# A change to a kernel

A Trainium2 kernel in Tile. Each change is traced through the code before it is run; then its result is given, and at the end why.

## The inputs

From the reference program:

~~~python
D_MODEL = 2048
BATCH = 1
SEQ = 256
DEPTH = 2
N_MIXERS = 2
N_MLA_LAYERS = (DEPTH + 1) // 2
N_GDN_LAYERS = DEPTH // 2
RMS_EPS = 1e-6
MLA_HEADS = 16
MLA_Q_RANK = 512
MLA_KV_RANK = 512
MLA_NOPE_DIM = 128
MLA_ROPE_DIM = 64
MLA_V_DIM = 128
MLA_QK_DIM = MLA_NOPE_DIM + MLA_ROPE_DIM
MLA_IN_DIM = MLA_Q_RANK + MLA_KV_RANK + MLA_ROPE_DIM
ROPE_THETA = 10000.0
Q_BLOCK = 128
GDN_QK_HEADS = 16
GDN_V_HEADS = 32
GDN_HEAD_DIM_K = 128
GDN_HEAD_DIM_V = 128
GDN_KEY_DIM = GDN_QK_HEADS * GDN_HEAD_DIM_K
GDN_VALUE_DIM = GDN_V_HEADS * GDN_HEAD_DIM_V
GDN_CONV_DIM = 2 * GDN_KEY_DIM + GDN_VALUE_DIM
GDN_IN_DIM = GDN_CONV_DIM + GDN_VALUE_DIM + 2 * GDN_V_HEADS
GDN_CONV = 4
GDN_CHUNK = 64
D_FF = 5632
FFN_CONV = 3
kernel_name = "hybrid_mla_gdn_convffn"
_drawn_inputs = setup_inputs
def setup_inputs(seed: int = 0) -> dict:
    key = jax.random.key(seed)
    ks = iter(jax.random.split(key, 32))
    def nrm(shape, scale):
        return jax.random.normal(next(ks), shape, jnp.float32) * scale
    def gain(shape):
        return 1.0 + nrm(shape, 0.02)
    D = D_MODEL
    x = jax.random.normal(next(ks), (BATCH, SEQ, D), jnp.float32)
    offs = jax.random.randint(next(ks), (BATCH, 1), 0, 1024, dtype=jnp.int32)
    positions = (jnp.arange(SEQ, dtype=jnp.int32)[None, :] + offs).astype(jnp.int32)
    nm, ng = N_MLA_LAYERS, N_GDN_LAYERS
    A = jax.random.uniform(next(ks), (ng, GDN_V_HEADS), jnp.float32, 1.0, 16.0)
    dt = jnp.exp(jax.random.uniform(next(ks), (ng, GDN_V_HEADS), jnp.float32,
                                    math.log(1e-3), math.log(0.1)))
    return {
        "x": x,
        "positions": positions,
        "mla_norm": gain((nm, D)),
        "mla_w_in": nrm((nm, D, MLA_IN_DIM), D ** -0.5),
        "mla_q_norm": gain((nm, MLA_Q_RANK)),
        "mla_kv_norm": gain((nm, MLA_KV_RANK)),
        "mla_w_uq": nrm((nm, MLA_Q_RANK, MLA_HEADS * MLA_QK_DIM), MLA_Q_RANK ** -0.5),
        "mla_w_ukv": nrm((nm, MLA_KV_RANK, MLA_HEADS * (MLA_NOPE_DIM + MLA_V_DIM)), MLA_KV_RANK ** -0.5),
        "mla_w_o": nrm((nm, MLA_HEADS * MLA_V_DIM, D), (MLA_HEADS * MLA_V_DIM) ** -0.5),
        "gdn_norm": gain((ng, D)),
        "gdn_w_in": nrm((ng, D, GDN_IN_DIM), D ** -0.5),
        "gdn_conv_w": nrm((ng, GDN_CONV, GDN_CONV_DIM), GDN_CONV ** -0.5),
        "gdn_a_log": jnp.log(A),
        "gdn_dt_bias": dt + jnp.log(-jnp.expm1(-dt)),
        "gdn_out_norm": gain((ng, GDN_HEAD_DIM_V)),
        "gdn_w_o": nrm((ng, GDN_VALUE_DIM, D), GDN_VALUE_DIM ** -0.5),
        "ffn_norm": gain((DEPTH, D)),
        "ffn_w_up": nrm((DEPTH, D, 2 * D_FF), D ** -0.5),
        "ffn_conv_w": nrm((DEPTH, FFN_CONV, 2 * D_FF), FFN_CONV ** -0.5),
        "ffn_conv_b": nrm((DEPTH, 2 * D_FF), 0.01),
        "ffn_w_down": nrm((DEPTH, D_FF, D), D_FF ** -0.5),
        "final_norm": gain((D,)),
    }
def setup_inputs(seed=0):
    import zlib
    import numpy as np
    out = dict(_drawn_inputs(seed))
    spreads = {}
    factors = {'mla_norm': 6.275,
     'mla_q_norm': 8.0,
     'mla_kv_norm': 7.813,
     'gdn_norm': 3.553,
     'gdn_out_norm': 19.327,
     'ffn_conv_b': 32.911,
     'final_norm': 7.635,
     'ffn_norm': 8.0}
    for name, (base, spread) in spreads.items():
        noise = np.random.default_rng([zlib.crc32(name.encode()), seed]).standard_normal(out[name].shape)
        drawn = base * np.exp(spread * noise) if base else spread * noise
        out[name] = __import__('jax').numpy.asarray(drawn.astype(out[name].dtype))
    for name, factor in factors.items():
        out[name] = (out[name] * factor).astype(out[name].dtype)
    return out
~~~

## The kernel

This version passes the check below. Parts that the changes do not touch are left out, as marked.

~~~python
import math
import numpy as np
import concourse.bacc as _bacc
import concourse.bass as bass
import concourse.tile as tile
from concourse import mybir
from concourse.bass_utils import run_bass_kernel_spmd
F32 = mybir.dt.float32
F32R = mybir.dt.float32r
I32 = mybir.dt.int32
AF = mybir.ActivationFunctionType
ALU = mybir.AluOpType
E = mybir.EngineType
ENGINES = {E.PE, E.Activation, E.DVE, E.Pool, E.SP}
AX = mybir.AxisListType
PSUM = bass.MemoryType.PSUM
DRAM = bass.MemoryType.DRAM
P = 128
T = 256
D = 2048
KD = D // P
EPS = 1e-6
MLA_H = 16
RANK = 512
NOPE = 128
ROPE = 64
QK = NOPE + ROPE
THETA = 10000.0
QKH = 16
VH = 32
KEY = 2048
VAL = 4096
CONV_DIM = 2 * KEY + VAL
DFF = 5632
NFT = 2 * DFF // P
NEG = -3.0e38
WB = 4
ORDER = "q0 v0 q1 z0 v1 q2 z1 v2 q3 o0 z2 v3 o1 q4 z3 v4 o2 q5 z4 v5 q6 o3 z5 q7 v6 o4 z6 v7 o5 z7 o6 o7"
V_MLA = 0
V_GDN = V_MLA + 16
V_FFN = V_GDN + 16
V_FIN = V_FFN + 32
V_QN = V_FIN + 16
V_KVN = V_QN + 4
V_ON = V_KVN + 4
V_FCW = V_ON + 1
V_FCB = V_FCW + 2 * 3 * NFT
V_GCW = V_FCB + 2 * NFT
V_ALOG = V_GCW + 4 * (CONV_DIM // P)
V_DTB = V_ALOG + 1
NV = V_DTB + 1
C_ID = 0
C_TRI = 128
C_REST = 256
C_CMASK = 384
C_FREQ = 512
C_SIGN = 513
C_AB = 514
NCONST = 515
def shape_consts():
    c = np.zeros((P, NCONST), np.float32)
    i = np.arange(P)
    c[:, C_ID:C_ID + P] = np.eye(P)
    c[:, C_TRI:C_TRI + P] = i[:, None] <= i[None, :]
    c[:, C_REST:C_REST + P] = i[:, None] > i[None, :]
    c[:, C_CMASK:C_CMASK + P] = np.where(i[None, :] <= i[:, None], 0.0, NEG)
    f = THETA ** (-np.arange(0, ROPE, 2, dtype=np.float64) / ROPE)
    c[:, C_FREQ] = f.astype(np.float32)[i % 32]
    c[:, C_SIGN] = np.where((i // 32) % 2 == 0, -1.0, 1.0)
    c[:, C_AB] = np.where(i < 96, -1.0, 1.0)
    return c
def bc(ap, pos, n):
    a = ap.unsqueeze(pos)
    s = list(a.shape)
    s[pos] = n
    return a.broadcast_to(s)
class Flow:
    def __init__(self, trunk):
        self.t = trunk
        self.steps, self.tasks, self.events = [], [], set()
        self.now = 0
        self.used = {"acc": 0, "m": 0}
    def step(self, load, products, opens=False, needs=None):
        self.steps.append([load, products, opens, needs, None])
    def banks(self, n):
        while self.used["m"] + n > 4:
            yield 1
        self.used["m"] += n
    def release(self, n, of="m"):
        self.used[of] -= n
    def mark(self, *e):
        self.events.add(e)
    def until(self, *e):
        while e not in self.events:
            yield 1
    def spawn(self, gen, wait=1):
        self.tasks.append([self.now + wait, gen])
    def run_tasks(self):
        for task in list(self.tasks):
            if task[0] <= self.now:
                r = next(task[1], None)
                if r is None:
                    self.tasks.remove(task)
                else:
                    task[0] = self.now + r
# ... lines 106 to 125 left out
class Trunk:
    def __init__(self, tc, d, pools):
        self.tc, self.nc, self.d = tc, tc.nc, d
        self.cp, self.wp, self.hp, self.sp, self.acc, self.mp, self.dp = pools
        self.uid = 0
    def n(self, s):
        self.uid += 1
        return f"{s}_{self.uid}"
    def misc(self):
        return self.mp.tile([P, 512], F32, tag="m", name=self.n("m"))
    def setup(self):
        nc, cp = self.nc, self.cp
        self.const = cp.tile([P, NCONST], F32, name="const")
        self.vec = cp.tile([P, NV], F32, name="vec")
        self.h = [self.hp.tile([P, 4, T], F32, name=f"h{g}", tag=f"h{g}") for g in range(4)]
# ... lines 141 to 147 left out
        for nm, v in (("d", 1.0 / D), ("r", 1.0 / RANK)):
            t = cp.tile([P, P], F32, name=f"ones_{nm}")
# ... lines 150 to 152 left out
        for i, v in enumerate((EPS,)):
            t = cp.tile([P, 1], F32, name=f"eps{i}")
            nc.gpsimd.memset(t, v)
            self.eps[v] = t
        t = cp.tile([P, 1], F32, name="warm")
        nc.scalar.activation(t, self.eps[EPS], AF.Identity)
        self.x2 = [self.hp.tile([P, 4, 2, T], F32R, name=f"x2{g}", tag=f"x2{g}") for g in range(4)]
    def weights(self, src, shape, views=None, split=None):
        return self.split(self.load(src, shape), split or shape, views)
    def load(self, src, shape):
        raw = self.wp.tile([P] + shape, F32, tag="raw", name=self.n("raw"), bufs=5)
        for part, sv in (src if isinstance(src, list) else [(slice(None), src)]):
            self.nc.sync.dma_start(raw[:, :, part], sv)
        return raw
    def split(self, raw, shape, views=None):
        nc = self.nc
        wh = self.wp.tile([P] + shape, F32R, tag="wh", name=self.n("wh"), bufs=WB)
        wl = self.wp.tile([P] + shape, F32R, tag="wl", name=self.n("wl"), bufs=WB)
        for dst, of in views or ((lambda t: t, lambda t: t),):
            nc.scalar.activation(dst(wh), of(raw), AF.Copy)
            nc.vector.tensor_tensor(dst(wl), of(raw), dst(wh).bitcast(F32), ALU.subtract)
        return wh, wl
    def chunk(self, w, r0, c0, nk=2, cols=512, views=None):
        return self.weights(w[r0:r0 + nk * P, c0:c0 + cols].rearrange("(k p) m -> p k m", p=P), [nk, cols], views)
    def mm3(self, ps, ws, xs, start, stop):
        wh, wl = ws
        xh, xl = xs
        mm = self.nc.tensor.matmul
        mm(ps, wh, xh, start=start, stop=False, skip_group_check=True)
        mm(ps, wh, xl, start=False, stop=False, skip_group_check=True)
        mm(ps, wl, xh, start=False, stop=stop, skip_group_check=True)
    def banks(self):
        return [self.acc.tile([P, 512], F32, tag="acc", name=self.n("acc")) for _ in range(2)]
    def columns(self, ps, wt, k0, first, last, xs, nk=2):
        wh, wl = wt
        for k in range(nk):
            xh, xl = xs(k0 + k)
            for n in range(4):
                c = slice(n * P, n * P + P)
                self.mm3(ps[n // 2][:, (n % 2) * T:(n % 2) * T + T],
                         (wh[:, k, c], wl[:, k, c]), (xh, xl),
                         first and k == 0 and n % 2 == 0, last and k == nk - 1)
    def wide(self, w, r0, c0, nk, x2, ps=None, last=True):
        mm = self.nc.tensor.matmul
        first = ps is None
        if first:
            ps = [(self.acc if n % 2 else self.mp).tile([P, 512], F32, tag="acc" if n % 2 else "m",
# ... lines 200 to 211 left out
    def x_of(self, k):
        x = self.x2[k // 4][:, k % 4]
        return x[:, 0, :], x[:, 1, :]
    def group_d(self, w, c0, before=None):
        ps = self.banks()
        self.rows(ps, w, 0, c0, KD, self.x_of, before=before)
        return ps
    def rows(self, ps, w, r0, c0, nk, xs, first=True, last=True, before=None):
        for k in range(0, nk, 2):
            if before:
                before(k)
            self.columns(ps, self.chunk(w, r0 + k * P, c0), k, first and k == 0, last and k == nk - 2, xs)
    def norm_begin(self):
        self.sq = self.sp.tile([P, T], F32, tag="sqacc", name=self.n("sqacc"))
    def split_scaled(self, hi, lo, src, w0, tiles):
        nc = self.nc
        for n in tiles:
            nc.scalar.activation(hi[:, n, :], src[:, n, :], AF.Identity, scale=self.vec[:, w0 + n:w0 + n + 1])
        for n in tiles:
            nc.vector.scalar_tensor_tensor(lo[:, n, :], src[:, n, :], self.vec[:, w0 + n:w0 + n + 1],
                                           hi[:, n, :].bitcast(F32), ALU.mult, ALU.subtract)
    def sumsq(self, dst, src, first):
        nc = self.nc
        s = self.sp.tile([P, 4, T], F32, tag="sq4", name=self.n("sq4"))
        nc.gpsimd.tensor_tensor(s, src, src, ALU.mult)
        nc.gpsimd.tensor_tensor(s[:, 0:2, :], s[:, 0:2, :], s[:, 2:4, :], ALU.add)
        if first:
            nc.gpsimd.tensor_tensor(dst, s[:, 0, :], s[:, 1, :], ALU.add)
        else:
            nc.gpsimd.tensor_tensor(s[:, 0, :], s[:, 0, :], s[:, 1, :], ALU.add)
            nc.gpsimd.tensor_tensor(dst, dst, s[:, 0, :], ALU.add)
    def norm_group(self, g, w0):
        self.split_scaled(self.x2[g][:, :, 0, :], self.x2[g][:, :, 1, :], self.h[g], w0 + 4 * g, range(4))
        self.sumsq(self.sq, self.h[g], g == 0)
    def rsqrt(self, dst, sq, ones, eps):
        n = sq.free_size()
        ps = self.misc()
        self.nc.tensor.matmul(ps[:, :n], self.ones[ones], sq, start=True, stop=True)
        self.nc.scalar.activation(dst, ps[:, :n], AF.Sqrt, bias=self.eps[eps])
        self.nc.vector.reciprocal(dst, dst)
    def norm_end(self):
        if self.sq is None:
            return
        self.rstd = self.sp.tile([P, T], F32, tag="rstd", name=self.n("rstd"), bufs=2)
        self.rsqrt(self.rstd, self.sq, "d", EPS)
        self.sq = None
    def residual(self, g, ps):
        for b in range(2):
            hv = self.h[g][:, 2 * b:2 * b + 2, :]
            self.nc.vector.tensor_tensor(hv, ps[b].rearrange("p (n t) -> p n t", t=T), hv, ALU.add)
    def rope_tables(self, pool):
        nc, c = self.nc, self.const
        pi = self.sp.tile([P, T], I32, tag="ropet", name="pos_i", bufs=2)
        nc.gpsimd.dma_start(pi, self.d["positions"].broadcast_to([P, T]))
        a = self.sp.tile([P, T], F32, tag="ropes", name="ang", bufs=2)
        k = self.sp.tile([P, T], F32, tag="ropet", name="angk", bufs=2)
# ... lines 268 to 281 left out
        self.cos = pool.tile([P, T], F32, name="cos")
        self.sin = pool.tile([P, T], F32, name="sin")
# ... lines 284 to 289 left out
    def rope(self, dst, x):
        nc = self.nc
        s = self.sp.tile([P, T], F32, tag="ropes", name=self.n("ropes"), bufs=2)
        t = self.sp.tile([P, T], F32, tag="ropet", name=self.n("ropet"), bufs=2)
        for a, b in ((0, 1), (1, 0), (2, 3), (3, 2)):
            nc.scalar.activation(s[32 * a:32 * a + 32, :], x[32 * b:32 * b + 32, :], AF.Copy)
        nc.vector.tensor_tensor(t, x, self.cos, ALU.mult)
        nc.gpsimd.tensor_tensor(s, s, self.sin, ALU.mult)
        nc.gpsimd.tensor_tensor(dst, t, s, ALU.add)
    def latent(self, ps, w0, nm):
        nc = self.nc
        c = self.mla.tile([P, 4, T], F32, tag="lat", name=f"lat_{nm}")
        hi = self.mla.tile([P, 4, T], F32R, name=f"lath_{nm}")
        lo = self.mla.tile([P, 4, T], F32R, name=f"latl_{nm}")
# ... lines 304 to 306 left out
        s = self.mla.tile([P, T], F32, tag="latsq", name=self.n("latsq"))
        self.sumsq(s, c, True)
        r = self.mla.tile([P, T], F32, tag="latr", name=self.n("latr"))
# ... lines 310 to 318 left out
        ps = self.banks()
# ... lines 320 to 330 left out
        ps = self.banks()
# ... lines 332 to 347 left out
    def attention(self, b):
# ... lines 349 to 352 left out
        scale = QK ** -0.5
        mask = self.const[:, C_CMASK:C_CMASK + P]
        s0 = self.mla.tile([P, 4, P], F32, tag="s0", name=f"s0_{b}")
        s1 = self.mla.tile([P, 4, T], F32, tag="s1", name=f"s1_{b}")
        def score(dst, hh, qs, ke):
            mm(dst, qn[:, hh, qs], kn[:, hh, 0:ke], start=True, stop=False)
            mm(dst, qr[:, hh // 2, qs], kr[:, hh % 2, 0:ke], start=False, stop=True)
        ps = self.misc()
# ... lines 361 to 370 left out
        st = self.mla.tile([P, 2, 4], F32, tag="smax", name=f"smax_{b}")
        z = self.mla.tile([P, 2, 4], F32, tag="ssum", name=f"ssum_{b}")
# ... lines 373 to 380 left out
        pt = self.mla.tile([P, 4, 3, P], F32, tag="pt", name=f"pt_{b}")
        for j, src in enumerate((s0, s1[:, :, 0:P], s1[:, :, P:T])):
# ... lines 383 to 386 left out
        oh = self.mla.tile([P, 4, T], F32R, tag="oh", name=f"oh_{b}", bufs=2)
        ol = self.mla.tile([P, 4, T], F32R, tag="ol", name=f"ol_{b}", bufs=2)
# ... lines 389 to 399 left out
    def mla_out(self, b, o, final):
        for g in range(4):
            ps = self.banks()
            self.rows(ps, self.d["mla_w_o"], b * 512, g * 512, 4, o)
            self.residual(g, ps)
            if final is not None:
                self.norm_group(g, final)
    def mla_layer(self, pool):
# ... lines 408 to 410 left out
        def arrive(k):
            g, n = k // 4, k % 4
            self.load_x(g, n)
            self.split_scaled(self.x2[g][:, :, 0, :], self.x2[g][:, :, 1, :], self.h[g], V_MLA + 4 * g, range(n, n + 2))
            if n == 2:
                self.sumsq(self.sq, self.h[g], g == 0)
# ... lines 417 to 424 left out
        ps = self.misc()
# ... lines 426 to 431 left out
        krx = pool.tile([P, T], F32, name="krx")
        krr = pool.tile([P, T], F32, name="krr")
        self.kr = pool.tile([P, 2, T], F32, name="kr")
# ... lines 435 to 439 left out
        for nm, shape in (("qn", [4, T]), ("qr", [2, T]), ("kn", [4, T]), ("v", [2, 4, P])):
            setattr(self, nm, [pool.tile([P] + shape, F32, name=f"{nm}{i}") for i in range(2)])
        def heads(b):
            for pr in range(2):
                self.mla_q(b, pr)
            for pr in range(2):
                self.mla_kv(b, pr)
# ... lines 447 to 456 left out
    def ffn_conv(self, layer, ps, tile0):
        nc = self.nc
        u = self.ffn.tile([P, 4, T + 2], F32, tag="u", name=self.n("u"), bufs=2)
        self.norm_end()
        c = self.ffn.tile([P, 4, T], F32, tag="conv", name=self.n("conv"), bufs=4)
# ... lines 462 to 473 left out
    def ffn_pair(self, layer, j):
        nc = self.nc
        w = self.d["ffn_w_up"][layer]
        x2 = lambda k: self.x2[k // 4][:, k % 4]
        g = self.ffn_conv(layer, self.wide(w, 0, j * 512, KD, x2), 4 * j)
        nc.scalar.activation(g, g, AF.Silu)
        u = self.ffn_conv(layer, self.wide(w, 0, DFF + j * 512, KD, x2), DFF // P + 4 * j)
        nc.vector.tensor_tensor(u, u, g, ALU.mult)
        a = self.ffn.tile([P, 4, 2, T], F32R, tag="a", name=self.n("a"), bufs=6)
        nc.scalar.activation(a[:, :, 0, :], u, AF.Copy)
        nc.vector.tensor_tensor(a[:, :, 1, :], u, a[:, :, 0, :].bitcast(F32), ALU.subtract)
        return a
    def ffn_down(self, layer, j0, acts, final):
        w = self.d["ffn_w_down"][layer]
        n = len(acts)
        for g in range(4):
            ps = None
            for i, a in enumerate(acts):
                ps = self.wide(w, (j0 + i) * 512, g * 512, 4, lambda k: a[:, k], ps, i == n - 1)
            for i in range(4):
                for half in (0, T):
                    self.nc.vector.tensor_tensor(self.h[g][:, i, :], ps[i][:, half:half + T], self.h[g][:, i, :], ALU.add)
            if final is not None:
                final(g)
    def ffn_layer(self, layer, pool, final):
        self.ffn = pool
        self.ffn_down(layer, 0, [self.ffn_pair(layer, j) for j in range(5)], None)
        acts = [self.ffn_pair(layer, j) for j in range(5, 11)]
        self.norm_begin()
        self.ffn_down(layer, 5, acts, final)
# ... lines 504 to 507 left out
        ps = self.misc()
# ... lines 509 to 518 left out
    def gdn_gates(self, ps):
# ... lines 520 to 522 left out
        tl = lambda i: self.sp.tile([P, T], F32, tag=("ropes", "ropet")[i % 2], name=f"gate{i}", bufs=2)
# ... lines 524 to 531 left out
        al = self.g.tile([P, 1], F32, name="al")
# ... lines 533 to 549 left out
        gt = self.g.tile([P, 2, 64], F32, name="gt")
        yield from self.f.banks(1)
        ps = self.misc()
# ... lines 553 to 560 left out
        ps = self.misc()
        row = self.sp.tile([VH, T], F32, tag="ropes", name="grow", bufs=2)
# ... lines 563 to 568 left out
        for b in range(2):
            v.tensor_scalar(self.cneg[:, 2 * b, :], ps[:, b * VH:b * VH + VH], -1.0, None, ALU.mult)
            v.tensor_tensor(self.cb[:, b, :], ps[:, b * VH:b * VH + VH], gt[:, b, 0:VH], ALU.add)
        v.tensor_copy(self.cneg[:, 1, :], ps[:, 64:64 + VH])
        nc.gpsimd.dma_start(self.grow, row)
        self.f.release(1)
        self.f.mark("gates")
    def gdn_conv(self, ps, tiles, dst):
        nc = self.nc
        yield from self.f.until("rstd")
        self.u_at = (self.u_at + 1) % 2
        u = self.us[self.u_at]
        for b in range(2):
            nc.vector.tensor_tensor(u[:, 2 * b:2 * b + 2, 3:], ps[b].rearrange("p (n t) -> p n t", t=T),
                                    bc(self.rstd, 1, 2), ALU.mult)
        self.f.release(2, "acc")
        yield 1
        for n in range(4):
            w = lambda i: self.vec[:, V_GCW + i * (CONV_DIM // P) + tiles[n]:][:, 0:1]
            nc.scalar.activation(dst[:, n, :], u[:, n, 3:T + 3], AF.Identity, scale=w(3))
            for i in (2, 1, 0):
                nc.vector.scalar_tensor_tensor(dst[:, n, :], u[:, n, i:T + i], w(i), dst[:, n, :], ALU.mult, ALU.add)
            yield 1
        yield 1
        nc.scalar.activation(dst, dst, AF.Silu)
        yield 1
    def gdn_decays(self, b):
        nc = self.nc
        hs = slice(4 * b, 4 * b + 4)
        at = self.g.tile([P, 4, 3, P], F32, tag="at", name=f"at_{b}", bufs=2)
        nl = self.g.tile([P, 4, 2, P], F32, tag="nl", name=f"nl_{b}", bufs=2)
        self.at[b], self.nl[b] = at, nl
        src = self.grow[hs, :].partition_broadcast(P)
        nc.sync.dma_start(at[:, :, 0:2, :].rearrange("p h c i -> p h (c i)"), src)
        nc.sync.dma_start(at[:, :, 2, :], src[:, :, P:T])
        nc.sync.dma_start(nl.rearrange("p h c i -> p h (c i)"), src)
        nc.gpsimd.tensor_tensor(at, at, bc(self.cneg[:, :, hs].rearrange("p c h -> p h c"), 3, P), ALU.add)
        for c in (0, 2):
            nc.gpsimd.affine_select(at[:, :, c, :], at[:, :, c, :], pattern=[[0, 4], [1, P]], base=0,
                                    channel_multiplier=-1, compare_op=ALU.is_ge, fill=-1.0e4)
        nc.gpsimd.tensor_tensor(nl, bc(self.cb[:, :, hs].rearrange("p c h -> p h c"), 3, P), nl, ALU.subtract)
        nc.gpsimd.affine_select(nl, nl, pattern=[[0, 4], [0, 2], [-1, P]], base=0,
                                channel_multiplier=1, compare_op=ALU.is_gt, fill=-1.0e4)
    def gdn_exps(self, b):
        self.nc.scalar.activation(self.at[b], self.at[b], AF.Exp)
        self.nc.scalar.activation(self.nl[b], self.nl[b], AF.Exp)
        self.f.mark("dec", b)
    def gdn_qk(self, b, ps):
        nc = self.nc
        mm = nc.tensor.matmul
        qk = self.g.tile([P, 4, T], F32, tag="qk", name=f"qk_{b}")
        yield from self.gdn_conv(ps, [2 * b, 2 * b + 1, QKH + 2 * b, QKH + 2 * b + 1], qk)
        yield from self.f.until("dec", b)
        at, nl = self.at[b], self.nl[b]
        hs4 = slice(4 * b, 4 * b + 4)
        p21 = self.g.tile([P, 4, P], F32, tag="p21", name=f"p21_{b}", bufs=2)
        sm = self.g.tile([P, 4, 2, 2], F32, tag="sm", name=f"sm_{b}", bufs=2)
        bk = self.g.tile([P, 2, 2, 4], F32, tag="bk", name=f"bk_{b}", bufs=2)
        dk, dq, rk2, rk = (sm[:, i].rearrange("p e c -> p (e c)") for i in range(4))
        self.p21[b], self.bk[b], self.eq[b] = p21, bk, sm[:, 1]
        def grams(e):
            q, k = qk[:, e, :], qk[:, 2 + e, :]
            kk, kq = self.misc(), self.misc()
            for ps, m in ((kk, k), (kq, q)):
                mm(ps[:, 0:T], k[:, 0:P], m, start=True, stop=True)
                mm(ps[:, T:T + P], k[:, P:T], m[:, P:T], start=True, stop=True)
            for c, ps in enumerate((kk, kq)):
                mm(ps[:, 3 * P:4 * P], q[:, c * P:c * P + P], q[:, c * P:c * P + P], start=True, stop=True)
            return kk, kq
        def norms(e, kk, kq):
            hs, es = slice(2 * e, 2 * e + 2), slice(2 * e, 2 * e + 2)
            junk = self.g.tile([P, P], F32, tag="junk", name=f"junk_{b}_{e}")
            for dst, ps, c in ((dk[:, 2 * e:], kk, 0), (dk[:, 2 * e + 1:], kk, 2), (dq[:, 2 * e:], kk, 3),
                               (dq[:, 2 * e + 1:], kq, 3)):
                nc.vector.scalar_tensor_tensor(junk, ps[:, c * P:c * P + P], 1.0, self.ident, ALU.mult, ALU.mult,
                                               accum_out=dst[:, 0:1])
            nc.vector.tensor_scalar(rk2[:, es], dk[:, es], -1.0, -1e-6, ALU.mult, ALU.add)
            nc.vector.reciprocal(rk2[:, es], rk2[:, es])
            for c in range(2):
                nc.vector.scalar_tensor_tensor(nl[:, hs, c, :], bc(kk[:, 2 * c * P:2 * c * P + P], 1, 2),
                                               rk2[:, 2 * e + c:2 * e + c + 1], nl[:, hs, c, :], ALU.mult, ALU.mult)
        def weigh(e, kk, kq):
            hs = slice(2 * e, 2 * e + 2)
            nc.vector.tensor_tensor(p21[:, hs, :], bc(kk[:, P:2 * P], 1, 2), at[:, hs, 1, :], ALU.mult)
            nc.vector.tensor_tensor(at[:, hs].rearrange("p h c i -> p h (c i)"), bc(kq[:, 0:3 * P], 1, 2),
                                    at[:, hs].rearrange("p h c i -> p h (c i)"), ALU.mult)
        yield from self.f.banks(2)
        ps = grams(0)
        yield 1
        norms(0, *ps)
        weigh(0, *ps)
        self.f.release(2)
        yield from self.f.banks(2)
        ps = grams(1)
        yield 1
        norms(1, *ps)
        nc.scalar.activation(rk, rk2, AF.Sqrt, scale=-1.0)
        self.f.mark("sys", b)
        weigh(1, *ps)
        self.f.release(2)
        yield 1
        for i, r in ((0, 3), (1, 2)):
            nc.vector.tensor_tensor(bk[:, i].rearrange("p c (e h) -> p c e h", h=2),
                                    self.beta[:, :, hs4].rearrange("p c (e h) -> p c e h", h=2),
                                    bc(sm[:, r].rearrange("p e c -> p c e"), 3, 2), ALU.mult)
        nc.vector.tensor_scalar(dq, dq, 128 * EPS, 128 * EPS * 1e-6, ALU.mult, ALU.add)
        self.f.mark("kk", b)
    def gdn_decay_line(self):
        yield from self.f.until("gates")
        for b in range(VH // 4):
            if b > 1:
                yield from self.f.until("o", b - 2)
                yield 1
            self.gdn_decays(b)
            self.decays_done += 1
            yield 5
            self.gdn_exps(b)
    def gdn_inverse_line(self):
        for b in range(VH // 4):
            yield from self.f.until("sys", b)
            yield 1
            yield from self.gdn_invert(b)
            yield 2
            self.f.mark("inv", b)
    def gdn_invert(self, b):
        nc = self.nc
        e = nc.gpsimd
        nl = self.nl[b]
        n = self.decays_done
        dr = [self.dp.tile([4, 8, 32, 32], F32, tag=f"inv{i}", name=f"inv{i}_{b}", bufs=2) for i in range(2)]
        t = self.g.tile([32, 32, 32], F32, tag="ti", name=f"ti_{b}")
        tmp = self.g.tile([32, 256], F32, tag="tmp", name=f"tmp_{b}")
        for a in range(4):
            s = slice(32 * a, 32 * a + 32)
            nc.sync.dma_start(dr[0][a].rearrange("s i j -> i s j"), nl[s, :, :, s].rearrange("p h c j -> p (h c) j"))
        nc.sync.dma_start(t, dr[0].rearrange("a s i j -> (a s) i j"))
        e.memset(t.rearrange("p i j -> p (i j)")[:, 0:1024:33], 1.0)
        for i in range(1, 31):
            m = 31 - i
            tv = tmp[:, 0:m * i].rearrange("p (r c) -> p r c", c=i)
            e.tensor_tensor(tv, t[:, i + 1:, i:i + 1].broadcast_to([32, m, i]),
                            t[:, i:i + 1, 0:i].broadcast_to([32, m, i]), ALU.mult)
            e.tensor_tensor(t[:, i + 1:, 0:i], t[:, i + 1:, 0:i], tv, ALU.add)
            if i in (8, 16):
                yield 6
        e.dma_start(dr[1].rearrange("a s i j -> (a s) i j"), t)
        yield 6 + 3 * (self.decays_done - n)
        if b:
            yield from self.f.until("merge", b - 1)
        for a in range(4):
            nc.sync.dma_start(self.tl[32 * a:32 * a + 32, :, 32 * (a % 2):32 * (a % 2) + 32], dr[1][a].rearrange("s i j -> i s j"))
    def gdn_merge(self, b):
        nc = self.nc
        mm = nc.tensor.matmul
        ut, tl = self.ut, self.tl
        nl = self.nl[b].rearrange("p h c j -> p (h c) j")
        quad = [slice(32 * a, 32 * a + 32) for a in range(4)]
        for a, c in enumerate(quad):
            nc.vector.transpose(ut[c, :, c], tl[c, :, quad[a % 2]])
        yield 1
        y = self.g.tile([P, 8, 64], F32, tag="y", name=f"y_{b}")
        yield from self.f.banks(1)
        p1 = self.misc()
        for lo in (0, 64):
            a, c = slice(lo, lo + 32), slice(lo + 32, lo + 64)
            for s in range(8):
                mm(p1[a, s * 32:s * 32 + 32], nl[c, s, a], ut[c, s, c], start=True, stop=True)
        yield 1
        for lo in (0, 64):
            a = slice(lo, lo + 32)
            nc.vector.tensor_copy(y[a, :, 0:32], p1[a, 0:256].rearrange("p (s j) -> p s j", j=32))
        self.f.release(1)
        yield 1
        yield from self.f.banks(1)
        p2 = self.misc()
        for lo in (0, 64):
            a = slice(lo, lo + 32)
            for s in range(8):
                mm(p2[a, s * 32:s * 32 + 32], tl[a, s, 0:32], y[a, s, 0:32], start=True, stop=True)
        yield 1
        for lo in (0, 64):
            a, c = slice(lo, lo + 32), slice(lo + 32, lo + 64)
            nc.vector.tensor_copy(ut[a, :, c], p2[a, 0:256].rearrange("p (s j) -> p s j", j=32))
        self.f.release(1)
        nc.vector.transpose(tl[quad[1], :, quad[0]], ut[quad[0], :, quad[1]])
        yield 1
        yield from self.f.banks(1)
        p4 = self.misc()
        lo, hi = slice(0, 64), slice(64, P)
        v = lambda ps: ps[lo, :].rearrange("p (s j) -> p s j", j=64)
        for s in range(8):
            mm(v(p4)[:, s, :], nl[hi, s, lo], ut[hi, s, hi], start=True, stop=True)
        yield 1
        nc.vector.tensor_copy(y[lo], v(p4))
        self.f.release(1)
        yield 1
        yield from self.f.banks(1)
        p5 = self.misc()
        for s in range(8):
            mm(v(p5)[:, s, :], tl[lo, s, :], y[lo, s, :], start=True, stop=True)
        self.f.mark("merge", b)
        yield 1
        nc.vector.tensor_copy(ut[lo, :, hi], v(p5))
        self.f.release(1)
        yield 1
    def gdn_heads(self, b):
        nc = self.nc
        mm = nc.tensor.matmul
        f = self.f
        yield from f.until("inv", b)
        yield 1
        yield from self.gdn_merge(b)
        yield from f.until("x", b)
        yield 1
        x, at = self.x[b], self.at[b]
        hv = lambda ps: ps.rearrange("p (h c) -> p h c", c=P)
        def solve(t):
            ps = self.misc()
            for h in range(4):
                mm(hv(ps)[:, h, :], self.ut[:, 2 * h + t, :], x[:, t, h, :], start=True, stop=True)
            return ps
        yield from f.banks(1)
        ps = solve(0)
# ... lines 792 to 796 left out
        ps = self.misc()
# ... lines 798 to 800 left out
        t = self.g.tile([P, 4, P], F32, tag="x1", name=f"x1_{b}")
        nc.vector.tensor_tensor(t, hv(ps), bc(self.bk[b][:, 1, 1, :], 2, P), ALU.mult)
        f.release(1)
        nc.vector.tensor_tensor(x[:, 1], x[:, 1], t, ALU.add)
        yield 1
        yield from f.banks(1)
        ps = solve(1)
        yield 1
        nc.scalar.activation(x[:, 1], hv(ps), AF.Copy)
        f.release(1)
        while self.z_end[b] > f.now + 3:
            yield 1
        yield 1
        s = self.g.tile([P, 2, 4], F32, tag="os", name=f"os_{b}")
        r = self.g.tile([P, 2, 4], F32, tag="or", name=f"or_{b}")
# ... lines 816 to 825 left out
        junk = self.g.tile([P, P], F32, tag="osq", name=f"osq_{b}")
# ... lines 827 to 830 left out
        for t in range(2):
            nc.vector.scalar_tensor_tensor(r[:, t, :].rearrange("p (e h) -> p e h", h=2),
                                           s[:, t, :].rearrange("p (e h) -> p e h", h=2), 1.0 / 128,
                                           bc(self.eq[b][:, :, t], 2, 2), ALU.mult, ALU.add)
        nc.scalar.activation(r, r, AF.Sqrt)
        yield 1
        nc.vector.reciprocal(r, r)
        yield from f.until("z", b)
        z = self.z[b]
        for t in range(2):
# ... lines 841 to 844 left out
            if t == 0:
                yield 1
        yield 1
        oh = self.g.tile([P, 4, T], F32R, tag="oh", name=f"gh_{b}", bufs=2)
        ol = self.g.tile([P, 4, T], F32R, tag="ol", name=f"gl_{b}", bufs=2)
        w = self.vec[:, V_ON:V_ON + 1]
        for pr in range(2):
# ... lines 852 to 860 left out
            nc.scalar.activation(oh[:, hs, :], pv, AF.Identity, scale=w)
            nc.vector.scalar_tensor_tensor(ol[:, hs, :], pv, w, oh[:, hs, :].bitcast(F32), ALU.mult, ALU.subtract)
            f.release(1)
        self.go[b] = oh, ol
        f.mark("y", b)
    def gdn_v(self, b, ps):
        nc = self.nc
        f = self.f
        vt = self.g.tile([P, 4, T], F32, tag="vt", name=f"vt_{b}")
        yield from self.gdn_conv(ps, [2 * QKH + 4 * b + n for n in range(4)], vt)
        yield from f.until("kk", b)
        if b:
            yield from f.until("o", b - 1)
        x = self.g.tile([P, 2, 4, P], F32, tag="x", name=f"x_{b}")
        self.x[b] = x
        for t in range(2):
            yield from f.banks(1)
            ps = self.misc()
            for n in range(4):
                nc.tensor.transpose(ps[:, n * P:n * P + P], vt[:, n, t * P:t * P + P], self.ident)
            yield 1
            nc.vector.tensor_tensor(x[:, t], ps.rearrange("p (n c) -> p n c", c=P),
                                    bc(self.bk[b][:, 0, t, :], 2, P), ALU.mult)
            f.release(1)
        f.mark("x", b)
    def gdn_z(self, b, ps):
        if b:
            yield from self.f.until("y", b - 1)
        z = self.g.tile([P, 2, 4, P], F32, tag="z", name=f"z_{b}")
        for t in range(2):
            self.nc.scalar.activation(z[:, t].rearrange("p h c -> p (h c)"), ps[t], AF.Silu, scale=self.rcol[:, t:t + 1])
        self.z[b] = z
        self.f.release(2, "acc")
        self.f.mark("z", b)
        return
        yield
    def gdn_residual(self, g, ps, final):
        self.residual(g, ps)
        self.f.release(2, "acc")
        if final is not None:
            if g == 0:
                self.norm_begin()
            self.norm_group(g, final)
        return
        yield
    def gdn_layer(self, pool):
        nc = self.nc
        mm = nc.tensor.matmul
        self.g = pool
        self.decays_done = 0
        self.us = [pool.tile([P, 4, T + 3], F32, name=f"us{i}") for i in range(2)]
        self.u_at = 0
        for u in self.us:
            nc.gpsimd.memset(u[:, :, 0:3], 0.0)
        self.ut = pool.tile([P, 8, P], F32, name="ut")
        self.tl = pool.tile([P, 8, 64], F32, name="tl")
        for t in (self.ut, self.tl):
            nc.gpsimd.memset(t, 0.0)
        self.rcol = pool.tile([P, 2], F32, name="rcol")
        self.beta = pool.tile([P, 2, VH], F32, name="beta")
        self.cneg = pool.tile([P, 3, VH], F32, name="cneg")
        self.cb = pool.tile([P, 2, VH], F32, name="cb")
        self.grow = self.dp.tile([VH, T], F32, name="grow_dram")
        self.rstd = self.sp.tile([P, T], F32, tag="rstd", name="rstd_gdn", bufs=2)
        nb = VH // 4
        for nm in ("at", "nl", "p21", "bk", "eq", "x", "z", "go", "z_end"):
            setattr(self, nm, {})
        f = self.f = Flow(self)
        sq, self.sq = self.sq, None
        w_in, w_o = self.d["gdn_w_in"], self.d["gdn_w_o"]
        rows = lambda w, r, n, c0, c: w[r * P:r * P + n * P, c0:c0 + c].rearrange("(k p) m -> p k m", p=P)
        def products(n, k, xs, start, stop):
            def go(wh, wl):
                if start:
                    n["ps"] = self.banks()
                self.columns(n["ps"], (wh, wl), k, start, stop, xs)
                if stop:
                    f.spawn(n["end"](n["ps"]))
            return go
        def qk(b):
            n = {"end": lambda ps: self.gdn_qk(b, ps)}
            for k in range(0, KD, 2):
                def load(k=k):
                    r = rows(w_in, k, 2, 0, 2 * KEY)
                    return self.load([(slice(i * 256, i * 256 + 256), r[:, :, i * KEY + b * 256:i * KEY + b * 256 + 256])
                                      for i in range(2)], [2, 512])
                f.step(load, products(n, k, self.x_of, k == 0, k == KD - 2), k == 0)
                if b == 0 and k >= KD - 6 and k < KD - 2:
                    gates((k - KD + 6) * 4)
        gate = {}
        def gates(k0):
            def go(wh, wl):
                if k0 == 0:
                    f.used["m"] += 1
                    gate["ps"] = self.misc()
                for k in range(8):
                    self.mm3(gate["ps"][:, 0:T], (wh[:, k, :], wl[:, k, :]), self.x_of(k0 + k), k0 + k == 0, k0 + k == KD - 1)
                if k0:
                    f.spawn(self.gdn_gates(gate["ps"]))
            f.step(lambda: self.load(rows(w_in, k0, 8, CONV_DIM + VAL - 64, P), [8, P]), go)
        def v(b):
            n = {"end": lambda ps: self.gdn_v(b, ps)}
            for k in range(0, KD, 2):
                f.step(lambda k=k: self.load(rows(w_in, k, 2, 2 * KEY + b * 512, 512), [2, 512]),
                       products(n, k, self.x_of, k == 0, k == KD - 2), k == 0)
        def z(b):
            n = {}
            for k in range(0, KD, 2):
                def go(wh, wl, k=k):
                    if k == 0:
                        n["ps"] = self.banks()
                    ps = n["ps"]
                    for kk in range(2):
                        xh, xl = self.x_of(k + kk)
                        for t in range(2):
                            s = slice(t * P, t * P + P)
                            mm(ps[t], xh[:, s], wh[:, kk, :], start=k + kk == 0, stop=False)
                            mm(ps[t], xh[:, s], wl[:, kk, :], start=False, stop=False)
                            mm(ps[t], xl[:, s], wh[:, kk, :], start=False, stop=k + kk == KD - 1)
                    if k == KD - 2:
                        f.spawn(self.gdn_z(b, ps))
                f.step(lambda k=k: self.load(rows(w_in, k, 2, CONV_DIM + b * 512, 512), [2, 512]), go, k == 0)
            self.z_end[b] = len(f.steps)
        def out(b):
            xs = lambda k: (self.go[b][0][:, k, :], self.go[b][1][:, k, :])
            for g in range(4):
                n = {"end": lambda ps, g=g: self.gdn_residual(g, ps, V_FFN + 16 if b == nb - 1 else None)}
                for k in (0, 2):
                    def go(wh, wl, k=k, n=n):
                        products(n, k, xs, k == 0, k == 2)(wh, wl)
                    f.step(lambda k=k, g=g: self.load(rows(w_o, 4 * b + k, 2, g * 512, 512), [2, 512]), go, k == 0, ("y", b))
        for part in ORDER.split():
            {"q": qk, "v": v, "z": z, "o": out}[part[0]](int(part[1]))
        f.spawn(self.gdn_norms(sq), 0)
        f.spawn(self.gdn_decay_line(), 1)
# ... lines 996 to 999 left out
    def final_group(self, g):
        nc = self.nc
        if g == 0:
            self.y = [self.hp.tile([P, 4, T], F32, name=f"y{i}", tag=f"x2{i}") for i in range(4)]
            self.last_sq = self.sp.tile([P, 4, T], F32, tag="sq4", name="last_sq")
            self.r_last = self.sp.tile([P, 2], F32, tag="rlast", name="rlast")
# ... lines 1006 to 1014 left out
    def finish(self):
        nc = self.nc
        ps = self.misc()
# ... lines 1018 to 1024 left out
        ps = self.misc()
# ... lines 1026 to 1028 left out
        rc = self.sp.tile([P, T], F32, tag="rstd", name="rstd_last", bufs=2)
# ... lines 1030 to 1039 left out
        for n in range(4):
# ... lines 1041 to 1043 left out
            if n % 2:
                self.store(11 + n, self.y[3][:, n - 1:n + 1, :])
    def store(self, n, src):
        r = n * P
        self.nc.sync.dma_start(self.d["out"][r:r + src.shape[1] * P, :].rearrange("(c p) t -> p c t", p=P), src)
def body(tc, d):
    from contextlib import ExitStack
    with ExitStack() as es:
        pool = lambda name, bufs=1, **kw: es.enter_context(tc.tile_pool(name=name, bufs=bufs, **kw))
# ... lines 1053 to 1056 left out
        with tc.tile_pool(name="mla", bufs=1) as mp:
            t.mla_layer(mp)
        with tc.tile_pool(name="ffn0", bufs=1) as fp:
            t.ffn_layer(0, fp, lambda g: t.norm_group(g, V_GDN))
        with tc.tile_pool(name="gdn", bufs=1) as gp:
            with tc.manual_schedule(engines=ENGINES):
                t.gdn_layer(gp)
        with tc.tile_pool(name="ffn1", bufs=1) as fp:
# ... lines 1065 to 1084 left out
def kernel(**inputs):
    ins = layout(inputs)
    nc = _bacc.Bacc("TRN2", target_bir_lowering=False, num_devices=1)
    d = {k: nc.dram_tensor(f"in_{k}_dram", v.shape, mybir.dt.from_np(v.dtype), kind="ExternalInput").ap()
         for k, v in ins.items()}
    d["out"] = nc.dram_tensor("out_0_dram", (D, T), F32, kind="ExternalOutput").ap()
    with tile.TileContext(nc, schedule_with_timeline_sim=True) as tc:
        body(tc, d)
    r = run_bass_kernel_spmd(nc, [{f"in_{k}_dram": v for k, v in ins.items()}], core_ids=[0])
    return np.ascontiguousarray(r.results[0]["out_0_dram"].T)[None]
~~~

## The check

Each version is built for the chip and then run in the instruction-level simulator with its race detector on. The run must end, and the outputs must be finite and agree with the reference within bounds. A version can fail by a data race, a semaphore race, a deadlock, NaN or inf, wrong values, a read of memory that it has not written, or a refusal by the build. The simulator fills memory that was never written with NaN and refuses most reads of bytes that still belong to an earlier tile. Tile gives a tile its slot at its first write; tiles of one tag take their slots in the order in which the code first writes them, while other ready work may be reordered; a deadlock over slots is found when the kernel is built.

## Change 1, to the kernel above

~~~diff
--- before.py
+++ after.py
@@ -35,7 +35,7 @@
 NFT = 2 * DFF // P
 NEG = -3.0e38
 WB = 4
-ORDER = "q0 v0 q1 z0 v1 q2 z1 v2 q3 o0 z2 v3 o1 q4 z3 v4 o2 q5 z4 v5 q6 o3 z5 q7 v6 o4 z6 v7 o5 z7 o6 o7"
+ORDER = "q0 v0 q1 z0 v1 q2 z1 v2 q3 o0 z2 v3 o1 q4 z3 v4 q5 o2 z4 v5 q6 o3 z5 q7 v6 o4 v7 z6 o5 z7 o6 o7"
 V_MLA = 0
 V_GDN = V_MLA + 16
 V_FFN = V_GDN + 16
@@ -573,52 +573,62 @@
         nc.gpsimd.dma_start(self.grow, row)
         self.f.release(1)
         self.f.mark("gates")
-    def gdn_conv(self, ps, tiles, dst):
+    def gdn_conv(self, ps, tiles, nm, after):
         nc = self.nc
         yield from self.f.until("rstd")
-        self.u_at = (self.u_at + 1) % 2
-        u = self.us[self.u_at]
+        while not self.us:
+            yield 1
+        u = self.us.pop(0)
         for b in range(2):
             nc.vector.tensor_tensor(u[:, 2 * b:2 * b + 2, 3:], ps[b].rearrange("p (n t) -> p n t", t=T),
                                     bc(self.rstd, 1, 2), ALU.mult)
         self.f.release(2, "acc")
         yield 1
+        yield from self.f.until(*after)
+        dst = self.g.tile([P, 4, T], F32, tag=nm, name=self.n(nm))
         for n in range(4):
             w = lambda i: self.vec[:, V_GCW + i * (CONV_DIM // P) + tiles[n]:][:, 0:1]
             nc.scalar.activation(dst[:, n, :], u[:, n, 3:T + 3], AF.Identity, scale=w(3))
             for i in (2, 1, 0):
                 nc.vector.scalar_tensor_tensor(dst[:, n, :], u[:, n, i:T + i], w(i), dst[:, n, :], ALU.mult, ALU.add)
             yield 1
+        self.us.append(u)
         yield 1
         nc.scalar.activation(dst, dst, AF.Silu)
         yield 1
+        return dst
     def gdn_decays(self, b):
         nc = self.nc
-        hs = slice(4 * b, 4 * b + 4)
-        at = self.g.tile([P, 4, 3, P], F32, tag="at", name=f"at_{b}", bufs=2)
+        at = self.g.tile([P, 4, 3, P], F32, tag="at", name=f"at_{b}", bufs=3)
         nl = self.g.tile([P, 4, 2, P], F32, tag="nl", name=f"nl_{b}", bufs=2)
         self.at[b], self.nl[b] = at, nl
-        src = self.grow[hs, :].partition_broadcast(P)
+        src = self.grow[4 * b:4 * b + 4, :].partition_broadcast(P)
         nc.sync.dma_start(at[:, :, 0:2, :].rearrange("p h c i -> p h (c i)"), src)
         nc.sync.dma_start(at[:, :, 2, :], src[:, :, P:T])
         nc.sync.dma_start(nl.rearrange("p h c i -> p h (c i)"), src)
-        nc.gpsimd.tensor_tensor(at, at, bc(self.cneg[:, :, hs].rearrange("p c h -> p h c"), 3, P), ALU.add)
+        yield 2
+        for h in range(4):
+            for c in range(3):
+                nc.scalar.activation(at[:, h, c, :], at[:, h, c, :], AF.Exp, bias=self.cneg[:, c, 4 * b + h:4 * b + h + 1])
+            for c in range(2):
+                nc.scalar.activation(nl[:, h, c, :], nl[:, h, c, :], AF.Exp, bias=self.cb[:, c, 4 * b + h:4 * b + h + 1],
+                                     scale=-1.0)
+            if h % 2:
+                yield 1
         for c in (0, 2):
             nc.gpsimd.affine_select(at[:, :, c, :], at[:, :, c, :], pattern=[[0, 4], [1, P]], base=0,
-                                    channel_multiplier=-1, compare_op=ALU.is_ge, fill=-1.0e4)
-        nc.gpsimd.tensor_tensor(nl, bc(self.cb[:, :, hs].rearrange("p c h -> p h c"), 3, P), nl, ALU.subtract)
+                                    channel_multiplier=-1, compare_op=ALU.is_ge, fill=0.0)
         nc.gpsimd.affine_select(nl, nl, pattern=[[0, 4], [0, 2], [-1, P]], base=0,
-                                channel_multiplier=1, compare_op=ALU.is_gt, fill=-1.0e4)
-    def gdn_exps(self, b):
-        self.nc.scalar.activation(self.at[b], self.at[b], AF.Exp)
-        self.nc.scalar.activation(self.nl[b], self.nl[b], AF.Exp)
+                                channel_multiplier=1, compare_op=ALU.is_gt, fill=0.0)
+        self.decays_done += 1
+        yield 2
         self.f.mark("dec", b)
     def gdn_qk(self, b, ps):
         nc = self.nc
         mm = nc.tensor.matmul
-        qk = self.g.tile([P, 4, T], F32, tag="qk", name=f"qk_{b}")
-        yield from self.gdn_conv(ps, [2 * b, 2 * b + 1, QKH + 2 * b, QKH + 2 * b + 1], qk)
+        qk = yield from self.gdn_conv(ps, [2 * b, 2 * b + 1, QKH + 2 * b, QKH + 2 * b + 1], "qk", ("kk", b - 1))
         yield from self.f.until("dec", b)
+        yield from self.f.until("r", b - 2)
         at, nl = self.at[b], self.nl[b]
         hs4 = slice(4 * b, 4 * b + 4)
         p21 = self.g.tile([P, 4, P], F32, tag="p21", name=f"p21_{b}", bufs=2)
@@ -662,10 +672,11 @@
         ps = grams(1)
         yield 1
         norms(1, *ps)
-        nc.scalar.activation(rk, rk2, AF.Sqrt, scale=-1.0)
         self.f.mark("sys", b)
         weigh(1, *ps)
         self.f.release(2)
+        yield 1
+        nc.scalar.activation(rk, rk2, AF.Sqrt, scale=-1.0)
         yield 1
         for i, r in ((0, 3), (1, 2)):
             nc.vector.tensor_tensor(bk[:, i].rearrange("p c (e h) -> p c e h", h=2),
@@ -676,13 +687,10 @@
     def gdn_decay_line(self):
         yield from self.f.until("gates")
         for b in range(VH // 4):
-            if b > 1:
-                yield from self.f.until("o", b - 2)
-                yield 1
-            self.gdn_decays(b)
-            self.decays_done += 1
-            yield 5
-            self.gdn_exps(b)
+            yield from self.f.until("o", b - 3)
+            yield from self.f.until("merge", b - 2)
+            yield 1
+            yield from self.gdn_decays(b)
     def gdn_inverse_line(self):
         for b in range(VH // 4):
             yield from self.f.until("sys", b)
@@ -696,7 +704,7 @@
         nl = self.nl[b]
         n = self.decays_done
         dr = [self.dp.tile([4, 8, 32, 32], F32, tag=f"inv{i}", name=f"inv{i}_{b}", bufs=2) for i in range(2)]
-        t = self.g.tile([32, 32, 32], F32, tag="ti", name=f"ti_{b}")
+        t = self.sp.tile([32, 32, 32], F32, tag="sq4", name=f"ti_{b}")
         tmp = self.g.tile([32, 256], F32, tag="tmp", name=f"tmp_{b}")
         for a in range(4):
             s = slice(32 * a, 32 * a + 32)
@@ -712,9 +720,8 @@
             if i in (8, 16):
                 yield 6
         e.dma_start(dr[1].rearrange("a s i j -> (a s) i j"), t)
-        yield 6 + 3 * (self.decays_done - n)
-        if b:
-            yield from self.f.until("merge", b - 1)
+        yield 6 + self.decays_done - n
+        yield from self.f.until("merge", b - 1)
         for a in range(4):
             nc.sync.dma_start(self.tl[32 * a:32 * a + 32, :, 32 * (a % 2):32 * (a % 2) + 32], dr[1][a].rearrange("s i j -> i s j"))
     def gdn_merge(self, b):
@@ -726,7 +733,7 @@
         for a, c in enumerate(quad):
             nc.vector.transpose(ut[c, :, c], tl[c, :, quad[a % 2]])
         yield 1
-        y = self.g.tile([P, 8, 64], F32, tag="y", name=f"y_{b}")
+        y = self.g.tile([P, 8, 64], F32, tag="x1", name=f"y_{b}")
         yield from self.f.banks(1)
         p1 = self.misc()
         for lo in (0, 64):
@@ -777,6 +784,7 @@
         f = self.f
         yield from f.until("inv", b)
         yield 1
+        yield from f.until("solved", b - 1)
         yield from self.gdn_merge(b)
         yield from f.until("x", b)
         yield 1
@@ -805,6 +813,7 @@
         yield 1
         yield from f.banks(1)
         ps = solve(1)
+        f.mark("solved", b)
         yield 1
         nc.scalar.activation(x[:, 1], hv(ps), AF.Copy)
         f.release(1)
@@ -833,6 +842,7 @@
                                            s[:, t, :].rearrange("p (e h) -> p e h", h=2), 1.0 / 128,
                                            bc(self.eq[b][:, :, t], 2, 2), ALU.mult, ALU.add)
         nc.scalar.activation(r, r, AF.Sqrt)
+        f.mark("r", b)
         yield 1
         nc.vector.reciprocal(r, r)
         yield from f.until("z", b)
@@ -845,6 +855,7 @@
             if t == 0:
                 yield 1
         yield 1
+        yield from f.until("out", b - 2)
         oh = self.g.tile([P, 4, T], F32R, tag="oh", name=f"gh_{b}", bufs=2)
         ol = self.g.tile([P, 4, T], F32R, tag="ol", name=f"gl_{b}", bufs=2)
         w = self.vec[:, V_ON:V_ON + 1]
@@ -866,12 +877,10 @@
     def gdn_v(self, b, ps):
         nc = self.nc
         f = self.f
-        vt = self.g.tile([P, 4, T], F32, tag="vt", name=f"vt_{b}")
-        yield from self.gdn_conv(ps, [2 * QKH + 4 * b + n for n in range(4)], vt)
+        vt = yield from self.gdn_conv(ps, [2 * QKH + 4 * b + n for n in range(4)], "vt", ("x", b - 1))
         yield from f.until("kk", b)
-        if b:
-            yield from f.until("o", b - 1)
-        x = self.g.tile([P, 2, 4, P], F32, tag="x", name=f"x_{b}")
+        yield from f.until("o", b - 2)
+        x = self.g.tile([P, 2, 4, P], F32, tag="x", name=f"x_{b}", bufs=2)
         self.x[b] = x
         for t in range(2):
             yield from f.banks(1)
@@ -884,8 +893,7 @@
             f.release(1)
         f.mark("x", b)
     def gdn_z(self, b, ps):
-        if b:
-            yield from self.f.until("y", b - 1)
+        yield from self.f.until("y", b - 1)
         z = self.g.tile([P, 2, 4, P], F32, tag="z", name=f"z_{b}")
         for t in range(2):
             self.nc.scalar.activation(z[:, t].rearrange("p h c -> p (h c)"), ps[t], AF.Silu, scale=self.rcol[:, t:t + 1])
@@ -909,7 +917,6 @@
         self.g = pool
         self.decays_done = 0
         self.us = [pool.tile([P, 4, T + 3], F32, name=f"us{i}") for i in range(2)]
-        self.u_at = 0
         for u in self.us:
             nc.gpsimd.memset(u[:, :, 0:3], 0.0)
         self.ut = pool.tile([P, 8, P], F32, name="ut")
@@ -926,6 +933,10 @@
         for nm in ("at", "nl", "p21", "bk", "eq", "x", "z", "go", "z_end"):
             setattr(self, nm, {})
         f = self.f = Flow(self)
+        for e in ("kk", "x", "o", "merge", "solved", "r", "y", "out"):
+            f.mark(e, -1)
+            f.mark(e, -2)
+            f.mark(e, -3)
         sq, self.sq = self.sq, None
         w_in, w_o = self.d["gdn_w_in"], self.d["gdn_w_o"]
         rows = lambda w, r, n, c0, c: w[r * P:r * P + n * P, c0:c0 + c].rearrange("(k p) m -> p k m", p=P)
@@ -986,8 +997,10 @@
             for g in range(4):
                 n = {"end": lambda ps, g=g: self.gdn_residual(g, ps, V_FFN + 16 if b == nb - 1 else None)}
                 for k in (0, 2):
-                    def go(wh, wl, k=k, n=n):
+                    def go(wh, wl, k=k, g=g, n=n):
                         products(n, k, xs, k == 0, k == 2)(wh, wl)
+                        if g == 3 and k == 2:
+                            f.mark("out", b)
                     f.step(lambda k=k, g=g: self.load(rows(w_o, 4 * b + k, 2, g * 512, 512), [2, 512]), go, k == 0, ("y", b))
         for part in ORDER.split():
             {"q": qk, "v": v, "z": z, "o": out}[part[0]](int(part[1]))
~~~

### Trace

1. The diff, hunk by hunk.
   - `ORDER` is permuted: q5 moves before o2, and v7 before z6.
   - `gdn_conv` takes a `u` from the list `self.us`, waits on `after`, creates `dst` and returns it.
   - `gdn_decays` becomes a generator. `at` has 3 slots. The add and exp become ACT `Exp` with a bias, and the masks follow with `fill=0.0`. `gdn_exps` is gone.
   - `gdn_qk` waits on "kk" b-1 and "r" b-2, and the Sqrt for `rk` moves later.
   - `gdn_decay_line` waits on "o" b-3 and "merge" b-2.
   - `ti` moves to pool `sp`, tag "sq4". `y` moves to tag "x1".
   - Marks "solved", "r" and "out" are added. `x` gets 2 slots. Marks for -1, -2 and -3 are preset.

2. `ORDER`: are all items still present, with producers before consumers? q, v, z and o each appear with 0 to 7. Before o2 stand q2, v2, z2. Before o6 stand q6, v6, z6. `z_end` is filled for every b before the tasks run. Closed.

3. `u` ownership. Can both `us` entries be held by tasks that need a third? The holders are the earliest unfinished convolutions.
   - q(b) waits for "kk" b-1, which comes from q(b-1), already past its own convolution. That needs "dec" b-1 and "r" b-3.
   - v(b) waits for "x" b-1, which needs "kk" b-1 and "o" b-3.
   - First trip: q0 waits on ("kk",-1) and v0 on ("x",-1), both preset.
   - Middle: q5 waits on kk4, which needs r2. z2, v2 and q2 all precede q5.
   - Last: v7 waits on x6, which needs o4. z4 precedes v7.
   `self.us.append(u)` follows the last read of `u`; the Silu reads only `dst`. The columns 0:3 zeroed at setup are never overwritten. No cycle appears.

4. Accumulator banks. `release(2, "acc")` now comes after the pop of `u`, so a step may stall longer. By step 3 each holder finishes without a later product. z(b) holds two banks until "y" b-1, which now also needs "out" b-3. z3 needs y2, which needs out0, and o0 precedes z2. z7 needs y6, which needs out4, and o4 precedes z6. The stepping in `run` is left out, so only these dependences are checked.

5. Slots, in first-write order.
   - `qk` (1 slot): written after "kk" b-1, behind `grams(1)`, its last reader.
   - `vt` (1): written after "x" b-1, behind both transposes.
   - `nl` (2): written after "merge" b-2, marked after p5. Its last printed read is p4. The preset -2 and -1 serve b=0 and b=1.
   - `at` (3): written after "o" b-3. `x` (2): after "o" b-2. The marking line of "o" is left out.
   - `sm` (2): `eq[b]` is read last by the loop before the Sqrt of `r`, and "r" b-2 is awaited.
   - `oh`/`ol` (2): "out" b is marked after the g=3, k=2 products, the last reads.
   - "x1" (1): `y_b` is last read by p5, then `x1_b` is written in the same generator and last read before `solve(1)`. `y_{b+1}` waits on "solved" b, marked after `solve(1)`.
   - "sq4": `ti_b` is 32*32*4 = 4096 bytes, the same as [4,256] fp32. Inversions run one at a time. `sumsq` in this layer runs only for the last output, after all inversions.
   - `os`/`or`/`osq` (1): the targets `z_end[b]` of successive heads lie at least 16 ORDER steps apart, which likely separates the heads. The spawning of heads is left out.

6. `ut` and `tl`. Can merge b overwrite `ut` before solve b-1 reads it? `until("solved", b - 1)` stands ahead of `gdn_merge`, after the issue of `solve(1)`. `tl` is rewritten only after "merge" b-1, behind the p5 reads. Tile then derives the semaphores from that program order.

7. Decay arithmetic. The old `at` was exp(at + cneg). The new call gives exp(in + `cneg[:, c, 4*b+h]`), same index. The old `nl` was exp(cb - nl); the new uses `scale=-1.0` with bias `cb`, giving the same. The [P,1] biases are SBUF fp32, which the Trainium skill's ScalarE page allows as per-partition operands. "gates" is marked after `cneg` and `cb` are written. GpSimd touches only SBUF. A select with 0.0 after exp equals exp of -1e4, which underflows to 0.

8. Does the exp overflow before the mask? In the masked half the exponent is positive: a difference of running decays across up to 127 positions. With A up to 16, gate inputs of spread near 3.55 and dt bias from about -7 to -2, a mean softplus near 0.24 gives sums near 30*A, above 88 for many heads. So inf can arise in masked entries; the exact gate lines are left out.
   Who reads it? For c=0 and c=2, `affine_select` keeps i >= p and fills 0.0. For `nl` it keeps p > i. The operation selects rather than multiplies, so no 0*inf forms. c=1 pairs chunk 1 with the remaining decay of chunk 0, `ps[:, 64:64 + VH]`, which is nonpositive. "dec" is marked after the selects, and `norms` and `weigh` wait for it. The infinity stays inside the unread half. The one open point is whether the simulator objects to an intermediate inf; the check stated covers the outputs.

9. `rk` after `weigh(1)`: it reads `rk2`, written in both `norms`, and is consumed by `bk` after a further yield. "kk" still follows `bk` and the scaling of `dq`.

10. Space, in bytes per partition, from printed tiles.
   - gdn: `us` 8320, `ut` 4096, `tl` 2048, small ones 1472, `at` 18432, `nl` 8192, `qk` 4096, `p21` 4096, `sm`/`bk` 256, `junk`/`tmp`/x1 3584, `os`/`or`/`osq` 576, `vt` 4096, `x` 8192, `z` 4096, `oh`/`ol` 16384: 87936.
   - Weights 53248; `h` and `x2` 49152; `sp` 11296 at one slot by default; constants about 7392.
   The total is 209024, against the Trainium skill's SBUF figure of about 208 KiB, 212992. It fits by about 3,800 among printed tiles. Net growth is 6144 + 4096 - 4096 - 2048 = 4096.

11. Weighing. Waits, slots and indices close on printed lines. The riskiest new access is the ACT `Exp` over the unmasked square, whose overflow is closed by the `affine_select` with `fill=0.0` before "dec". A finite check on intermediates and the tight space remain as risks. The forecast is a pass, with E as the leading alternative.

Verdict before the run: it passes the check (chance of passing: 62 in 100).

### Result

The version produced NaN or inf.

~~~text
NonfiniteError: dt.float32@at_0_10697_set:[[1536, 128], [1, 128]]_acted has 2232 nonfinite elements, 13.623046875%
~~~

## Trying a fix

Step 8 found this overflow: `at_0`'s row pitch is 1536, the slice is one head's c of 128 by 128, with 2232 of 16384 infinite. The intermediate itself is refused. `at` and `nl` both need their masked inputs replaced before `Exp`, with signs suiting scale 1 and -1.

~~~diff
--- before.py
+++ after.py
@@ -607,4 +607,9 @@
         nc.sync.dma_start(at[:, :, 2, :], src[:, :, P:T])
         nc.sync.dma_start(nl.rearrange("p h c i -> p h (c i)"), src)
+        for c in (0, 2):
+            nc.gpsimd.affine_select(at[:, :, c, :], at[:, :, c, :], pattern=[[0, 4], [1, P]], base=0,
+                                    channel_multiplier=-1, compare_op=ALU.is_ge, fill=-3.0e4)
+        nc.gpsimd.affine_select(nl, nl, pattern=[[0, 4], [0, 2], [-1, P]], base=0,
+                                channel_multiplier=1, compare_op=ALU.is_gt, fill=3.0e4)
         yield 2
         for h in range(4):
@@ -616,9 +621,4 @@
             if h % 2:
                 yield 1
-        for c in (0, 2):
-            nc.gpsimd.affine_select(at[:, :, c, :], at[:, :, c, :], pattern=[[0, 4], [1, P]], base=0,
-                                    channel_multiplier=-1, compare_op=ALU.is_ge, fill=0.0)
-        nc.gpsimd.affine_select(nl, nl, pattern=[[0, 4], [0, 2], [-1, P]], base=0,
-                                channel_multiplier=1, compare_op=ALU.is_gt, fill=0.0)
         self.decays_done += 1
         yield 2
~~~

The fills reach `Exp` as about -3e4 plus `cneg` or `cb`. Gate sums are likely in the low thousands at most, so every masked result underflows to 0. Kept exponents in c 0 and 2 and in `nl`, and all of c 1, are nonpositive up to rounding. No tile or slot is added, and "dec" still follows all writes. The remaining risk is a second fault in the new waits or slot order that the first one hid. Chance of passing: 85 in 100.

The patched version passed the check.

The pass confirms that masking before `Exp` removes the nonfinite result; the patched version was not run on a chip. It cures the fault, both selects moved, though no run tested the `nl` half alone. `Exp` now waits for the selects, where in change 1 the selects waited for `Exp`. The bound on gate sums and the nonpositive exponents kept in `nl` are guesses at left-out lines, as `gt` enters `cb`.

## Why change 1 failed

The rule that decides the case is the check's "NaN or inf", which the simulator applies to the result of each activation as it is written, before a later select can discard entries. Fp32 exp overflows past about 88, and the change lets `Exp` see the whole square. The original kernel applied its selects with `fill=-1.0e4` first and then ran `gdn_exps`; that order protected it.

On a chip the select, decided by index, would replace those entries with 0.0 before "dec", so by the code only the checker objects.

The trace in hindsight. Step 8 estimated sums near 30*A, "above 88 for many heads", but set the fault aside with "The infinity stays inside the unread half". It named the simulator's objection to an intermediate inf as the "one open point", yet rested on "the check stated covers the outputs". The check's listed failure "NaN or inf" is not limited to outputs. Step 11 kept a finite check on intermediates as a risk, but called the overflow closed by the select before "dec": a line that runs after `Exp` cannot stop the output of `Exp` from being inf.

Step 7 argued equal final values and left the intermediates to step 8. The old order, mask first and `Exp` second, was in the diff and showed what the move removed. Step 10's sum recounts to 209024, and the build accepted the kernel. The patched version kept the change's waits and slots, and no second fault showed.

To carry over. When a change moves a mask from before an exp to after it, bound the exponent over the whole unmasked square, and count an overflow as a failure under a checker that inspects intermediate results, even if a later select discards it.
